# A change to a kernel

A Trainium2 kernel in raw Bass. Each change is traced through the code before it is run; then its result is given, and at the end why.

## The inputs

From the reference program:

~~~python
D_MODEL = 1024
BATCH = 1
SEQ = 1024
DEPTH = 1
DEC_BATCH = 8
DEC_SEQ = 1
PAST_LEN = 8192
PAGE_SIZE = 128
D_ATTN = D_MODEL // 2
D_CONV = D_MODEL // 2
N_HEADS = 8
HEAD_DIM = D_ATTN // N_HEADS
N_KV_HEADS = N_HEADS
N_IDX_HEADS = 8
IDX_DIM = 64
TOPK_MAX = 256
CONV_W = 31
N_BUCKETS = 32
MAX_DISTANCE = 128
Q_BLOCK = 128
EPS = 1e-6
D_IN_PROJ = 2 * D_ATTN + 2 * N_KV_HEADS * HEAD_DIM + N_IDX_HEADS * IDX_DIM + IDX_DIM + N_IDX_HEADS + 3 * D_CONV
kernel_name = "hymba_dsa_conformer_decode_step"
_drawn_inputs = setup_inputs
def setup_inputs(seed: int = 0) -> dict:
    key = jax.random.key(seed)
    ks = jax.random.split(key, 20)
    n_pages = PAST_LEN // PAGE_SIZE
    n_phys = (DEC_BATCH * n_pages * 5) // 4
    nrm = jax.random.normal
    f32 = jnp.float32
    x_prompt = nrm(ks[0], (BATCH, SEQ, D_MODEL), f32)
    x_sample = nrm(ks[1], (DEC_BATCH, DEC_SEQ, D_MODEL), f32)
    cache_k = nrm(ks[2], (DEPTH, n_phys, PAGE_SIZE, N_KV_HEADS, HEAD_DIM), f32)
    cache_v = nrm(ks[3], (DEPTH, n_phys, PAGE_SIZE, N_KV_HEADS, HEAD_DIM), f32)
    cache_k_idx = nrm(ks[4], (DEPTH, n_phys, PAGE_SIZE, IDX_DIM), f32)
    state_conv = 0.5 * nrm(ks[5], (DEPTH, DEC_BATCH, CONV_W - 1, D_CONV), f32)
    page_table = jax.random.permutation(ks[6], n_phys)[:DEC_BATCH * n_pages].reshape(DEC_BATCH, n_pages).astype(jnp.int32)
    rel_bias = 0.5 * nrm(ks[7], (N_BUCKETS, N_HEADS), f32)
    norm_g = 1.0 + 0.05 * nrm(ks[8], (DEPTH, D_MODEL), f32)
    w_in = nrm(ks[9], (DEPTH, D_MODEL, D_IN_PROJ), f32) * (D_MODEL ** -0.5)
    q_norm_g = 1.0 + 0.05 * nrm(ks[10], (DEPTH, HEAD_DIM), f32)
    k_norm_g = 1.0 + 0.05 * nrm(ks[11], (DEPTH, HEAD_DIM), f32)
    dw_w = nrm(ks[12], (DEPTH, CONV_W, D_CONV), f32) * (CONV_W ** -0.5)
    dw_b = 0.02 * nrm(ks[13], (DEPTH, D_CONV), f32)
    ln_g = 1.0 + 0.05 * nrm(ks[14], (DEPTH, D_CONV), f32)
    ln_b = 0.02 * nrm(ks[15], (DEPTH, D_CONV), f32)
    w_out = nrm(ks[16], (DEPTH, D_ATTN + D_CONV, D_MODEL), f32) * ((D_ATTN + D_CONV) ** -0.5)
    return {'x_prompt': x_prompt, 'x_sample': x_sample, 'cache_k': cache_k, 'cache_v': cache_v,
            'cache_k_idx': cache_k_idx, 'state_conv': state_conv, 'page_table': page_table,
            'rel_bias': rel_bias, 'norm_g': norm_g, 'w_in': w_in, 'q_norm_g': q_norm_g,
            'k_norm_g': k_norm_g, 'dw_w': dw_w, 'dw_b': dw_b, 'ln_g': ln_g, 'ln_b': ln_b,
            'w_out': w_out}
def setup_inputs(seed=0):
    import zlib
    import numpy as np
    out = dict(_drawn_inputs(seed))
    spreads = {}
    factors = {'rel_bias': 3.054, 'q_norm_g': 8.0, 'dw_b': 5.588, 'ln_g': 3.714, 'ln_b': 8.0}
    for name, (base, spread) in spreads.items():
        noise = np.random.default_rng([zlib.crc32(name.encode()), seed]).standard_normal(out[name].shape)
        drawn = base * np.exp(spread * noise) if base else spread * noise
        out[name] = jnp.asarray(drawn.astype(out[name].dtype))
    for name, factor in factors.items():
        out[name] = (out[name] * factor).astype(out[name].dtype)
    return out
~~~

## The kernel

This version passes the check below. Parts that the changes do not touch are left out, as marked.

~~~python
import concourse.bass as bass
from concourse import mybir
F32 = mybir.dt.float32
BF16 = mybir.dt.bfloat16
U16 = mybir.dt.uint16
U32 = mybir.dt.uint32
I32 = mybir.dt.int32
ALU = mybir.AluOpType
ACT = mybir.ActivationFunctionType
AXX = mybir.AxisListType.X
P = 128
D = 1024
KC = D // P
SEQ = 1024
NT = SEQ // P
# ... lines 16 to 26 left out
CW = 31
# ... lines 28 to 101 left out
        before = [(self.ds[u], self.n[u]) for u in self.units if self.n[u] and self.units[u] & self.units[unit]]
# ... lines 103 to 105 left out
    def full(self, tag):
        u, n = self.at[tag]
        return self.fs[u], n
# ... lines 109 to 115 left out
def build(nc, offs, x_prompt, x_sample, cache_k, cache_v, cache_ki, state_conv, page_table, rel_bias, norm_g,
# ... lines 117 to 168 left out
    gcT = sb("gcT", [P, 4, SEQ], F32, rGC)
# ... lines 170 to 175 left out
    conv = uT[:, :, CW - 1:CW - 1 + SEQ]
# ... lines 177 to 288 left out
    plan = PsumPlan(nc, units)
# ... lines 290 to 324 left out
    snew_ready = sem("snew_ready")
    drelu_done = sem("drelu_done")
    scd_out = [sem(f"scd_out{i}") for i in range(2)]
    sd_in = sem("sd_in")
    qz_ready = sem("qz_ready")
    relu_used = sem("relu_used")
    causal_done = sem("causal_done")
    masks_done = sem("masks_done")
    cand_ready = sem("cand_ready")
    act_counted = sem("act_counted")
    pool_step = sem("pool_step")
    ki_stored = sem("ki_stored")
    uzero_done = sem("uzero_done")
    last_rows_read = sem("last_rows_read")
    un_out = sem("un_out")
    u_done = sem("u_done")
    taps_done = sem("taps_done")
    chunk_out = sem("conv_chunk_out")
    chain_s = sem("dve_chain")
    zs_in = sem("zs_in")
    st_in = sem("st_in")
    d_step = {n: sem(f"d_{n}") for n in ("eqtot", "tot", "onehot", "idx", "isn", "bias", "u", "st", "cs", "ln", "lg", "negmax",
                                        "exp", "p", "mk", "rs", "mixa", "kuse")}
    kv_in = [sem(f"kv_in{i}") for i in range(3)]
    nmx_ready = sem("nmx_ready")
    exp_done = sem("exp_done")
    pv_done = sem("pv_done")
    at_ready = sem("at_ready")
    lnc = sem("ln_centered")
    lnq = sem("ln_squared")
    lnn = sem("ln_normed")
    lna = sem("ln_act")
    mixc_done = sem("mixc_done")
    x_again = [sem(f"x_again{i}") for i in range(2)]
    y_out = [sem(f"y_out{i}") for i in range(2)]
    NQ = [(g, t) for g in ("k", "q") for t in range(NT + 1)]
    SR = ["qi", "v", "ga"]
    TP3 = ROWS // 3
    PIECES = 12
    def piece_rows(m):
        a = m % 3 * TP3
        return a, min(TP3, SEQ - a)
    STEPS = [(i, h) for i in range(NT) for h in range(H)]
    IX = [(i, h) for i in range(2, NT) for h in range(H)]
# ... lines 369 to 379 stand in the diff
        return min(len(EV), (r + 1) * 9 // 10)
    def zn_stored(n):
        return 16 * sum(1 for j in range(n % 2, n + 1, 2) if NQ[j][0] == "k" or NQ[j][1] == NT)
    block = nc.Block()
    block.__enter__()
    @block.tensor
    def _(pe):
        seen = {}
        def wait(s, v):
            if seen.get(s.name, 0) < v:
                seen[s.name] = v
                pe.wait_ge(s, v)
        def begin(tag, unit):
            for s, v in plan.take(tag, unit):
                wait(s, v)
            return pt(tag)
        def mm(out, lhsT, rhs, start=True, stop=True):
            return nc.tensor.matmul(out, lhsT, rhs, start=start, stop=stop)
        def tr(out, in_, n=P):
            return nc.tensor.transpose(out, in_, ident[0:n, 0:n])
        wait(const_in, 16)
        for t in range(NT):
            wait(x_normed, t + 1)
            for half in range(2):
                o = begin(("xt", t, half), f"b{(2 * t + half) % 4}")
                for k in range(4):
                    last = tr(o[:, k * P:(k + 1) * P], xn[:, t, (4 * half + k) * P:(4 * half + k + 1) * P])
                last.then_inc(plan.fill_sem(("xt", t, half)), 1)
        wait(x_normed, NT + 1)
        o = begin(("xt", NT, 0), "b4")
        for k in range(KC):
            last = tr(o[:, k * NB:(k + 1) * NB], xs[:, k * P:(k + 1) * P], NB)
        last.then_inc(plan.fill_sem(("xt", NT, 0)), 1)
        wait(chan_in, 16 * 4)
        o = begin("chw", "b5")
        for c in range(4):
            last = tr(o[:, c * (CW + 3):(c + 1) * (CW + 3)], rows34[:, c * P:(c + 1) * P], CW + 3)
        last.then_inc(plan.fill_sem("chw"), 1)
        ring = [0]
        def natural(g, t):
            gi = ORDER.index(g)
            n = COLS[g][1]
            wait(w_in_sem[gi % 2], 16 * (gi // 2 + 1))
            for half in range(2 if t < NT else 1):
# ... lines 424 to 439 left out
        def back_to_rows(g):
# ... lines 441 to 443 left out
            for c in range(4):
                last = tr(o[0:NB, c * P:(c + 1) * P], sx[:, c, :])
            last.then_inc(plan.fill_sem(("z", g, NT)), 1)
        def ki_transpose(t):
            wait(*plan.drained(("z", "kw", t)))
            o = begin(("kt", t), f"b{4 + t % 2}")
            tr(o[:, 0:P], kiN[:, t, :, :].rearrange("p a d -> p (a d)")).then_inc(plan.fill_sem(("kt", t)), 1)
# ... lines 451 to 459 left out
        def last_rows(c):
            wait(u_done, 3 * c + 3)
            o = begin("cp", "b6") if c == 0 else pt("cp")
            last = tr(o[0:CW - 1, c * P:(c + 1) * P], uT[:, c, SEQ:SEQ + CW - 1])
# ... lines 464 to 470 left out
        for m in range(PIECES):
# ... lines 472 to 474 left out
            if m == 5:
                wait(d_step["u"], 1)
                o = begin("urow", "b7")
                for c in range(4):
                    last = tr(o[0:NB, c * P:(c + 1) * P], sT[:, 1, c, :])
# ... lines 480 to 538 left out
        for c in range(4):
            last = tr(o[:, c * NB:(c + 1) * NB], srow[:, c * P:(c + 1) * P], NB)
# ... lines 541 to 564 left out
        def norm_transpose(n):
            g, t = NQ[n]
            if t == NT:
                return
            wait(zn_ready, n + 1)
            o = begin(("tr", g, t), f"b{4 + n % 2}")
            for c in range(4):
                last = tr(o[:, c * P:(c + 1) * P], zN[:, n % 2, c * P:(c + 1) * P])
            last.then_inc(plan.fill_sem(("tr", g, t)), 1)
        def mean_of(tag, c_ap, n, unit, stat):
            o = begin((stat, tag), unit)
            for c in range(4):
                last = mm(o[:, 0:n], const("mean"), c_ap[:, c], c == 0, c == 3)
            last.then_inc(plan.fill_sem((stat, tag)), 1)
        def sl(half):
            return slice(half * 512, (half + 1) * 512)
        def row_variances(half):
            wait(lnq, half + 1)
            o = begin(("vc", half), f"b{6 + half}")
            for j in range(4):
                for c in range(4):
                    last = mm(o[:, j:j + 1], lnsq[:, c, j * P:(j + 1) * P], const("mean")[:, 0:1], c == 0, c == 3)
            last.then_inc(plan.fill_sem(("vc", half)), 1)
        def spread_rows(half):
            wait(d_step["rs"], 1)
            o = begin(("rs", half), f"b{6 + half}")
            for j in range(4):
                a = 4 * half + j
                last = mm(o[:, j * P:(j + 1) * P], rst[:, a:a + 1].broadcast_to([P, P]), ident)
            last.then_inc(plan.fill_sem(("rs", half)), 1)
        for n, (g, t) in enumerate(NQ):
            natural(g, t)
            if n == 2:
                equal_before()
            if n >= 3:
                norm_transpose(n - 3)
            if n == 3:
                chosen_before()
            if 5 <= n <= 8:
                for s in range(4 * (n - 5), 4 * (n - 4)):
                    rank_row(s)
            if 9 <= n <= 10:
                rank_pages(2 * (n - 9))
                rank_pages(2 * (n - 9) + 1)
            if n == 11:
# ... lines 610 to 618 stand in the diff
            norm_transpose(n)
        tcount = [0]
        def t_unit():
            tcount[0] += 1
            return f"b{4 + tcount[0] % 2}"
        def scores(n):
            i, h = STEPS[n]
            wait(qz_ready, len(IX) + n + 1)
            begin(("S", n), (("b0", "b2") if i < 4 else ("SA", "SB"))[n % 2])
            L = (i + 1) * P
            o = pair_of(("S", n), L)
            for a in range(0, L, 512):
                b = min(a + 512, L)
                last = mm(o[:, a:b], qz[:, h % 2, n // 2 % 2, :], kT[:, h // 2, a:b])
            last.then_inc(plan.fill_sem(("S", n)), 1)
        def probs_transpose(n):
            i, h = STEPS[n]
            wait(exp_done, n + 1)
            for grp in range(0, i + 1, 4):
                o = begin(("pt", n, grp), t_unit())
                for kb in range(grp, min(grp + 4, i + 1)):
                    last = tr(o[:, (kb - grp) * P:(kb - grp + 1) * P], Pm[n % 3][:, kb * P:(kb + 1) * P])
                last.then_inc(plan.fill_sem(("pt", n, grp)), 1)
        def values(n):
            i, h = STEPS[n]
            if h == 0:
                begin(("o", i), "b6")
            o = pt(("o", i))
            for grp in range(0, i + 1, 4):
                wait(*plan.drained(("pt", n, grp)))
            for kb in range(i + 1):
                last = mm(o[:, h * HD:(h + 1) * HD], PTs[:, n % 2, kb * P:(kb + 1) * P], V[:, kb, h * HD:(h + 1) * HD],
                          kb == 0, kb == i)
            if h == H - 1:
                last.then_inc(plan.fill_sem(("o", i)), 1)
            else:
                last.then_inc(pv_done, 1)
        def mix_transpose(i):
            wait(at_ready, i + 1)
            o = begin(("mt", i), t_unit())
            for c in range(4):
                last = tr(o[:, c * P:(c + 1) * P], attn[:, c * P:(c + 1) * P])
            last.then_inc(plan.fill_sem(("mt", i)), 1)
        def small_transposes(tag, src, sem_v, n_in, width):
            wait(*sem_v)
            o = begin(tag, "b7")
            for c in range(4):
                last = tr(o[:, c * width:(c + 1) * width], src[:, c * P:(c + 1) * P], n_in)
            last.then_inc(plan.fill_sem(tag), 1)
        def decode_piece(n):
# ... lines 669 to 688 left out
            if n == 34:
                wait(d_step["lg"], 1)
                o = begin("lt", "b7")
                for tl in range(2):
                    last = tr(o[0:64, tl * P:(tl + 1) * P], LG[:, tl].rearrange("p b h -> p (b h)"))
                last.then_inc(plan.fill_sem("lt"), 1)
            if n == 38:
                wait(d_step["p"], 1)
                o = begin("pT", "b7")
                for tl in range(2):
                    last = tr(o[:, tl * 64:(tl + 1) * 64], LT[:, tl * P:(tl + 1) * P], 64)
# ... lines 700 to 702 left out
                mm(o[0:NB, 0:8], const("s64t", 64), s64[:, 8:16]).then_inc(plan.fill_sem("pn"), 1)
            if 41 <= n < 49:
                b = n - 41
                wait(*plan.drained("pT"))
                o = begin(("pv", b), t_unit())
                for tl in range(2):
                    s = 16 + 2 * b + tl
                    wait(kv_in[s % 3], 16 * (s // 3 + 1))
                    last = mm(o[0:NB, :], Pn[:, tl, b * 8:b * 8 + 8], KVr[:, s % 3, :], tl == 0, tl == 1)
                last.then_inc(plan.fill_sem(("pv", b)), 1)
            if 42 <= n < 50:
                b = n - 42
                if b == 0:
                    begin("att", "b7")
                wait(d_step["mk"], b + 1)
                last = mm(pt("att")[0:NB, :], const("e8", NB)[:, b * 8:b * 8 + 8], mk[:, b % 2, :], b == 0, b == NB - 1)
                if b == NB - 1:
                    last.then_inc(plan.fill_sem("att"), 1)
            if n == 52:
                small_transposes("mixa", zsr[:, 2, :], (d_step["mixa"], 1), NB, NB)
        wo = W[:].rearrange("p a k n -> p (a k n)").rearrange("p (k n) -> p k n", n=D)
        def project(u, k, unit):
            t, half = Y[u]
            rows = P if t < NT else NB
            if k == 0:
                wait(wout_in, 16)
                wait(mixc_done, 3 if t == NT else 2)
                wait(*plan.drained("mixa" if t == NT else ("mt", t)))
                begin(("y", u), unit)
            if t == NT:
                m = mixS[:, k, :]
            elif k < 4:
                m = qT[:, k, t * P:(t + 1) * P]
            else:
                m = conv[:, k - 4, t * P:(t + 1) * P]
            last = mm(pt(("y", u))[0:rows, :], m, wo[:, k, sl(half)], k == 0, k == KC - 1)
            if k == KC - 1:
                last.then_inc(plan.fill_sem(("y", u)), 1)
        for n in range(len(STEPS) + 3):
            if n < len(STEPS):
                scores(n)
            if 2 <= n <= len(STEPS) + 1:
                probs_transpose(n - 2)
            if n >= 3:
# ... lines 747 to 753 stand in the diff
        for u in range(YEARLY, len(Y)):
            if Y[u] == (NT - 1, 0):
                mix_transpose(NT - 1)
            for k in range(KC):
                project(u, k, f"b{u % 4}")
    @block.scalar
    def _(act):
        def copy(out, in_, tag, scale=1.0, func=ACT.Copy):
            act.wait_ge(*plan.full(tag))
            nc.scalar.activation(out, in_, func, scale=scale).then_inc(plan.drain_sem(tag), 1)
        def x_out(t):
            for half in range(2):
                copy(xT[:, 4 * half:4 * half + 4, t * P:(t + 1) * P], pt(("xt", t, half)).rearrange("p (k n) -> p k n", k=4), ("xt", t, half))
        act.wait_ge(cleared, 1)
        for t in range(NT + 1):
            act.wait_ge(x_in[t], 16)
            src = xn[:, t, :] if t < NT else xs[:, :]
            n = P if t < NT else NB
            if t:
                act.wait_ge(x_sq, t)
            nc.scalar.activation(sqj[0:n, :], src, ACT.Square, accum_out=ss[0:n, t:t + 1]).then_inc(x_sq, 1)
            if t >= 5:
                x_out(t - 5)
        for t in range(4, NT):
            x_out(t)
        copy(xT[:, :, SEQ:ROWS], pt(("xt", NT, 0))[:, 0:KC * NB].rearrange("p (k n) -> p k n", k=KC), ("xt", NT, 0))
        copy(chw[:].rearrange("p c w -> p (c w)"), pt("chw")[:, 0:4 * (CW + 3)], "chw")
        def ki_out(t):
            copy(kiT[:, t * P:(t + 1) * P], pt(("kt", t))[:, 0:P], ("kt", t))
        for t in range(NT + 1):
            tag = ("z", "kw", t)
            act.wait_ge(*plan.full(tag))
            if t < NT:
                nc.scalar.activation(kiN[:, t], pt(tag)[:, 0:HD].unsqueeze(1).broadcast_to([P, 2, HD]), ACT.Copy)
                nc.scalar.activation(wI[:, t, :], pt(tag)[:, HD:HD + 8], ACT.Copy, scale=8 ** -0.5).then_inc(plan.drain_sem(tag), 1)
            else:
                nc.scalar.activation(kiS[:, :], pt(tag)[0:NB, 0:HD], ACT.Copy)
                nc.scalar.activation(wS[:, :], pt(tag)[0:NB, HD:HD + 8], ACT.Copy, scale=8 ** -0.5).then_inc(plan.drain_sem(tag), 1)
            if t >= 2:
                ki_out(t - 2)
        ki_out(NT - 1)
        for h in range(H):
            copy(tprow[:, h, :], pt(("tp", h))[:, 0:FW], ("tp", h))
# ... lines 797 to 885 left out
        def evacuate(g, m):
# ... lines 887 to 899 left out
            if g == "gc":
                a, n = piece_rows(m)
                piece_out(g, m, gcT[:, m // 3, a:a + n], sT[:, 3], ACT.Silu)
# ... lines 903 to 906 left out
            act.wait_ge(cand_ready, r + 1)
            for j, i in enumerate((7, 6, 2)):
                s = sc(i)
                last = nc.scalar.activation(sgj[:, j, 0:s.shape[1]], s, ACT.Sign, bias=candn[:, j:j + 1].bitcast(F32),
                                            accum_out=acnt[:, j:j + 1])
            last.then_inc(act_counted, 1)
            while ev < evacuated_after(r):
                evacuate(*EV[ev])
                ev += 1
        while ev < len(EV):
            evacuate(*EV[ev])
            ev += 1
        def norm_out(n):
            g, t = NQ[n]
            if t < NT:
                dst = kT if g == "k" else qT
                if n == NT + 1:
                    act.wait_ge(d_step["bias"], 1)
                    act.wait_ge(masks_done, 1)
                if n == NT + 5:
                    act.wait_ge(*plan.full(("vc", 1)))
                copy(dst[:, :, t * P:(t + 1) * P], pt(("tr", g, t)).rearrange("p (c n) -> p c n", c=4), ("tr", g, t),
                     scale=1.0 if g == "k" else HD ** -0.5)
        def squares(n, c_ap, sq_ap):
            act.wait_ge(lnc, n + 1)
            for c in range(4):
                last = nc.scalar.activation(sq_ap[:, c], c_ap[:, c], ACT.Square)
            last.then_inc(lnq, 1)
        def silus(n, c_ap):
            act.wait_ge(lnn, n + 1)
            for c in range(4):
                last = nc.scalar.activation(c_ap[:, c], c_ap[:, c], ACT.Silu, scale=chw[:, c, CW + 1:CW + 2], bias=chw[:, c, CW + 2:CW + 3])
            last.then_inc(lna, 1)
        def half_of(n):
            return conv[:, :, n * 512:(n + 1) * 512]
        for n, (g, t) in enumerate(NQ):
            act.wait_ge(*plan.full(("z", g, t)))
            if n:
                act.wait_ge(nsq_used, n)
            else:
                act.wait_ge(d_step["eqtot"], 1)
            r = P if t < NT else NB
            nc.scalar.activation(nsq[0:r, :], pt(("z", g, t))[0:r, :], ACT.Square).then_inc(nsq_done, 1)
            if n >= 3:
# ... lines 951 to 961 stand in the diff
            i, h = STEPS[n]
            L = (i + 1) * P
            act.wait_ge(nmx_ready, n + 1)
            nc.scalar.activation(Pm[n % 3][:, 0:L], Pm[n % 3][:, 0:L], ACT.Exp, bias=mx[:, n % 4, 1:2],
                                 accum_out=sums[:, n:n + 1]).then_inc(exp_done, 1)
        def probs_out(n):
            i, h = STEPS[n]
            for grp in range(0, i + 1, 4):
                w = min(4, i + 1 - grp) * P
                if n >= 2:
                    j = n - 2
                    if j % H == H - 1:
                        act.wait_ge(*plan.full(("o", j // H)))
                    else:
                        act.wait_ge(pv_done, j - j // H + 1)
                copy(PTs[:, n % 2, grp * P:grp * P + w], pt(("pt", n, grp))[:, 0:w], ("pt", n, grp))
        def mix_out(i):
            copy(qT[:, :, i * P:(i + 1) * P], pt(("mt", i)).rearrange("p (c n) -> p c n", c=4), ("mt", i))
        def flat(x):
            return x[:].rearrange("p c b -> p (c b)")
        def decode_piece(n):
            if n in (15, 16):
                half = n - 15
                copy(stT[:, :, half * 120:(half + 1) * 120], pt(("st", half))[:, 0:480].rearrange("p (c r) -> p c r", c=4), ("st", half))
            if n == 20:
                squares(2, cS, cSq)
            if n == 23:
                silus(2, cS)
            if n == 36:
                act.wait_ge(d_step["negmax"], 1)
                nc.scalar.activation(LT[:, :], LT[:, :], ACT.Exp, bias=s64[:, 3:4], accum_out=s64[:, 4:5]).then_inc(d_step["exp"], 1)
            if n == 39:
                copy(flat(Pn), pt("pT")[:, 0:P], "pT")
        for n in range(len(STEPS) + 2):
            if n % H == 6 and n > H:
                mix_out(n // H - 1)
            if n >= 2:
# ... lines 999 to 1005 stand in the diff
        steps = [0]
        vec = nc.vector
        def link(ins):
            steps[0] += 1
            ins.then_inc(chain_s, 1)
            v.wait_ge(chain_s, steps[0])
        def rsqrt(y, a, t):
            link(vec.tensor_scalar(y.bitcast(U32), a.bitcast(U32), 1, None, ALU.logical_shift_right))
            link(vec.tensor_scalar(y.bitcast(I32), y.bitcast(I32), -1.0, float(0x5f3759df), ALU.mult, ALU.add))
            for _ in range(3):
                link(vec.scalar_tensor_tensor(t, a, -0.5, y, ALU.mult, ALU.mult))
                link(vec.tensor_tensor(t, t, y, ALU.mult))
                link(vec.scalar_tensor_tensor(y, t, 1.5, y, ALU.add, ALU.mult))
        vec.memset(ss[:], 1.0).then_inc(cleared, 1)
        link(vec.memset(Qb[:].rearrange("p a b c d -> p (a b c d)"), 0.0))
        for j, i in enumerate((7, 6, 2)):
            link(vec.memset(halfn[:, j:j + 1], (i + 1) * P / 2.0))
        link(vec.memset(bit[:], 1 << 30))
        v.wait_ge(small_in, 16 * 6)
        for a, b in ((0, 2), (2, 5), (5, NT + 1)):
            v.wait_ge(x_sq, b)
            link(vec.tensor_scalar(ss[:, a:b], ss[:, a:b], 1.0 / D, EPS, ALU.mult, ALU.add))
            rsqrt(rst[:, a:b], ss[:, a:b], rtm[:, a:b])
            for t in range(a, b):
                r = P if t < NT else NB
                x = xn[:, t, :] if t < NT else xs[:, :]
                vec.scalar_tensor_tensor(x, x, rst[0:r, t:t + 1], gB[0:r, :], ALU.mult, ALU.mult).then_inc(x_normed, 1)
        v.wait_ge(pt_in, 32)
        link(vec.tensor_copy(pageF[:], pageI[:]))
        for ch in range(8):
            last = vec.tensor_scalar(pidx[:, ch, :], pageF[:], 8.0, float(ch), ALU.mult, ALU.add)
        last.then_inc(pidx_ready, 1)
        link(vec.tensor_copy(PTf[:, 0:4], ptN[:]))
        v.wait_ge(const_in, 16)
        link(vec.tensor_copy(PTf[:, 4:5], const("segbase")))
        v.wait_ge(*plan.drained(("z", "kw", NT)))
        vec.tensor_copy(wrep[:], wS[:, :].unsqueeze(1).broadcast_to([NB, 16, 8])).then_inc(wb_ready, 1)
        def cached_turn(n):
            for ch in range(4 * n, 4 * n + 4):
                v.wait_ge(cin_in[ch % 4], 16 * (ch // 4 + 1))
                if ch >= 4:
                    v.wait_ge(ct_used, ch - 3)
                vec.transpose(ct[:, ch % 4, :], cin[:, ch % 4, :]).then_inc(ct_ready, 1)
        cached_turn(0)
# ... lines 1050 to 1242 left out
        def norm(n):
# ... lines 1244 to 1252 left out
            if n >= 2:
                g2, t2 = NQ[n - 2]
                if t2 < NT:
                    v.wait_ge(*plan.full(("tr", g2, t2)))
                if g2 == "k" or t2 == NT:
                    v.wait_ge(zn_out[n % 2], zn_stored(n - 2))
            vec.tensor_tensor(o, z, nrs[0:r, :].unsqueeze(2).broadcast_to([r, H, HD]), ALU.mult).then_inc(plan.drain_sem(("z", g, t)), 1)
            v.wait_ge(*plan.drained(("z", g, t)))
            gain = gqB[0:r, 0 if g == "k" else 1, :].unsqueeze(1).broadcast_to([r, H, HD])
            vec.tensor_tensor(o, o, gain, ALU.mult).then_inc(zn_ready, 1)
        def center(n, tag, c_ap, w):
            v.wait_ge(*plan.full(("mn", tag)))
            m = pt(("mn", tag))[:, 0:w].unsqueeze(1).broadcast_to([P, 4, w])
            vec.tensor_tensor(c_ap, c_ap, m, ALU.subtract).then_inc(plan.drain_sem(("mn", tag)), 1)
            v.wait_ge(*plan.drained(("mn", tag)))
            vec.memset(dsc[:, 5:6], 0.0).then_inc(lnc, 1)
        def spread(tag, c_ap, w, r, t):
            v.wait_ge(*plan.full(("vr", tag)))
            vp = pt(("vr", tag))[:, 0:w]
            link(vec.tensor_scalar(vp, vp, EPS, None, ALU.add))
            rsqrt(r, vp, t)
            vec.tensor_tensor(c_ap, c_ap, r.unsqueeze(1).broadcast_to([P, 4, w]), ALU.mult).then_inc(plan.drain_sem(("vr", tag)), 1)
            v.wait_ge(*plan.drained(("vr", tag)))
            vec.memset(dsc[:, 6:7], 0.0).then_inc(lnn, 1)
        def gate(n, c_ap, g_ap, out):
            v.wait_ge(lna, n + 1)
            vec.tensor_tensor(out, c_ap, g_ap, ALU.mult).then_inc(mixc_done, 1)
        def half_of(x, n):
            return x[:, :, n * 512:(n + 1) * 512]
        for n in range(len(NQ)):
            norm(n)
            if 2 <= n <= 7:
                mask(n - 2)
            if n == 0:
                chosen()
            if n == 1:
                ranks()
            if 2 <= n <= 5:
                for s in range(4 * (n - 2), 4 * (n - 1)):
                    positions(s)
            if 6 <= n <= 7:
                pages(2 * (n - 6))
                pages(2 * (n - 6) + 1)
            if n == 7:
                addresses()
            if n == 8:
                for h in range(H):
                    key_bias(h)
# ... lines 1301 to 1307 stand in the diff
                    vec.tensor_scalar(ss[:, 4 * half:4 * half + 4], pt(tag)[:, 0:4], EPS, None, ALU.add).then_inc(plan.drain_sem(tag), 1)
# ... lines 1309 to 1315 stand in the diff
                    vec.tensor_tensor(c_ap, c_ap, pt(("rs", half)).unsqueeze(1).broadcast_to([P, 4, 512]), ALU.mult) \
# ... lines 1317 to 1324 stand in the diff
                link(vec.memset(s64[:], 0.0))
                link(vec.tensor_tensor(zsr[:, 3, :], zsr[:, 0, :], zsr[:, 1, :], ALU.mult))
                v.wait_ge(own_bias_in, 16)
                link(vec.reduce_sum(pn8[:, 0:8], zsr[:, 3, :].rearrange("p (h d) -> p h d", h=H), AXX))
                vec.scalar_tensor_tensor(pn8[:, 0:8], pn8[:, 0:8], HD ** -0.5, rb0[:, :], ALU.mult, ALU.add).then_inc(d_step["ln"], 1)
            if n == 17:
                for half in range(2):
                    v.wait_ge(*plan.drained(("st", half)))
                for c in range(4):
                    sp = stP[:].rearrange("p (b w) -> p b w", b=NB)
                    link(vec.tensor_tensor(sp, stT[:, c, :].rearrange("p (b w) -> p b w", b=NB),
                                           chw[:, c, 0:CW - 1].unsqueeze(1).broadcast_to([P, NB, CW - 1]), ALU.mult))
                    link(vec.reduce_sum(cS[:, c, :], sp, AXX))
                    link(vec.scalar_tensor_tensor(cS[:, c, :], sT[:, 1, c, :], chw[:, c, CW - 1:CW], cS[:, c, :], ALU.mult, ALU.add))
                    last = vec.tensor_scalar(cS[:, c, :], cS[:, c, :], chw[:, c, CW:CW + 1], None, ALU.add)
                    if c < 3:
                        link(last)
                last.then_inc(d_step["cs"], 1)
            if n == 19:
                center(2, "s", cS[:], NB)
            if n == 22:
                spread("s", cS[:], NB, rS[:, 0, :], rS[:, 1, :])
            if n == 24:
                gate(2, cS[:], sT[:, 3], mixS[:, 4:8, :])
            if 23 <= n < 31:
                b = n - 23
                for tl in range(2):
                    s = 2 * b + tl
                    v.wait_ge(*plan.full(("qb", b)))
                    v.wait_ge(kv_in[s % 3], 16 * (s // 3 + 1))
                    vec.tensor_tensor(prod[:], KVr[:, s % 3, :], pt(("qb", b)), ALU.mult).then_inc(d_step["kuse"], 1)
                    v.wait_ge(d_step["kuse"], s + 1)
                    last = vec.reduce_sum(LG[:, tl, b, :], prod[:].rearrange("p (h d) -> p h d", h=H), AXX)
                    if tl == 1:
                        last.then_inc(plan.drain_sem(("qb", b)), 1)
                        v.wait_ge(*plan.drained(("qb", b)))
                    else:
                        link(last)
            if n == 31:
                vec.scalar_tensor_tensor(LG[:].rearrange("p t b h -> p (t b h)"), LG[:].rearrange("p t b h -> p (t b h)"), HD ** -0.5,
                                         LB[:].rearrange("p t b h -> p (t b h)"), ALU.mult, ALU.add).then_inc(d_step["lg"], 1)
                v.wait_ge(*plan.full("isn"))
                vec.tensor_copy(s64[:, 0:1], pt("isn")[0:64, 0:1]).then_inc(plan.drain_sem("isn"), 1)
            if n == 32:
# ... lines 1369 to 1405 left out
                vec.memset(dsc[:, 4:5], 0.0).then_inc(d_step["mk"], 1)
            if n == 50:
                v.wait_ge(*plan.full("att"))
                vec.tensor_tensor(zsr[:, 2, :], zsr[:, 2, :], pt("att")[0:NB, :], ALU.add).then_inc(plan.drain_sem("att"), 1)
                v.wait_ge(*plan.drained("att"))
                vec.memset(dsc[:, 7:8], 0.0).then_inc(d_step["mixa"], 1)
            if n == 53:
                v.wait_ge(*plan.full("mixa"))
                vec.tensor_tensor(mixS[:, 0:4, :].rearrange("p c b -> p (c b)"), pt("mixa")[:, 0:32], sT[:, 2].rearrange("p c b -> p (c b)"),
                                  ALU.mult).then_inc(plan.drain_sem("mixa"), 1)
        def attn_out(i):
            link(vec.reciprocal(rs8[:], sums[:, i * H:(i + 1) * H]))
            v.wait_ge(*plan.full(("o", i)))
            if i >= 1:
                v.wait_ge(*plan.full(("mt", i - 1)))
            vec.tensor_tensor(attn[:].rearrange("p (h d) -> p h d", h=H), pt(("o", i)).rearrange("p (h d) -> p h d", h=H),
                              rs8[:].unsqueeze(2).broadcast_to([P, H, HD]), ALU.mult).then_inc(plan.drain_sem(("o", i)), 1)
            v.wait_ge(*plan.drained(("o", i)))
            vec.tensor_tensor(attn[:], attn[:], GA[:, i, :], ALU.mult).then_inc(at_ready, 1)
        def residual(u):
            t, half = Y[u]
            r = P if t < NT else NB
            v.wait_ge(x_again[u % 2], 16 * (u // 2 + 1))
            v.wait_ge(*plan.full(("y", u)))
            vec.tensor_tensor(GA[0:r, u % 2, :], GA[0:r, u % 2, :], pt(("y", u))[0:r, :], ALU.add).then_inc(plan.drain_sem(("y", u)), 1)
        for m in range(PIECES - 4, PIECES):
            v.wait_ge(*plan.drained(("zt", "gc", m)))
        v.wait_ge(zn_out[0], zn_stored(16))
        v.wait_ge(zn_out[1], zn_stored(17))
        v.wait_ge(tp_in, 16)
        for n, (i, h) in enumerate(STEPS):
            L = (i + 1) * P
            bw = min(BAND, L)
            m = sc(i) if i >= 2 else (cmask[:, P:2 * P] if i == 0 else cmask)
            if h == 3 and i >= 1:
                v.wait_ge(exp_done, i * H)
                attn_out(i - 1)
            v.wait_ge(*plan.full(("S", n)))
            s = pair_of(("S", n), L)
            link(vec.tensor_tensor(s[:, L - bw:L], s[:, L - bw:L], TP[:, h, BAND - bw:BAND], ALU.add))
            if n >= 3:
                i3 = STEPS[n - 3][0]
                v.wait_ge(*plan.full(("pt", n - 3, i3 // 4 * 4)))
            vec.tensor_tensor_reduce(out=Pm[n % 3][:, 0:L], in0=s, in1=m, scale=1.0, scalar=-3.0e38, op0=ALU.add, op1=ALU.max,
# ... lines 1450 to 1456 stand in the diff
        attn_out(NT - 1)
        for u in range(YEARLY, len(Y)):
            residual(u)
    @block.gpsimd
    def _(g):
        pool = nc.gpsimd
        pool.memset(qz[:].rearrange("p a b n -> p (a b n)"), 0.0).then_inc(pool_step, 1)
        pool.memset(uT[:, :, 0:CW - 1], 0.0).then_inc(uzero_done, 1)
        g.wait_ge(pidx_ready, 1)
        pages_ap = cache_ki.rearrange("a n (c k) d -> (a n c) (k d)", c=8)
        def load_cached(n):
            for ch in range(4 * n, 4 * n + 4):
                if n == 0:
                    for t in range(NT):
                        for half in range(2):
                            g.wait_ge(*plan.full(("xt", t, half)))
                else:
                    g.wait_ge(ct_ready, ch - 3)
                pool.indirect_dma_start(out=cin[:, ch % 4, :], out_offset=None, in_=pages_ap,
                                        in_offset=bass.IndirectOffsetOnAxis(ap=pidx[:, ch % 8, ch // 8:ch // 8 + 1], axis=0),
                                        bounds_check=NPHYS * 8 - 1, oob_is_err=False).then_inc(cin_in[ch % 4], 16)
        def loaded(n):
            for k in range(4):
                g.wait_ge(cin_in[k], 16 * n)
        load_cached(0)
        load_cached(1)
        loaded(2)
        for m in range(PIECES):
            a, n = piece_rows(m)
            g.wait_ge(*plan.drained(("zt", "glua", m)))
            g.wait_ge(*plan.drained(("zt", "glub", m)))
            d = uT[:, m // 3, CW - 1 + a:CW - 1 + a + n]
            pool.tensor_tensor(d, d, glua_r[:, m % 2, 0:n], ALU.mult).then_inc(u_done, 1)
        g.wait_ge(u_done, PIECES)
        for n in range(2, 8):
            load_cached(n)
        loaded(8)
        pool.memset(cmask, 0.0).then_inc(pool_step, 1)
        g.wait_ge(pool_step, 2)
        pool.affine_select(out=cmask[:, P:2 * P], in_=cmask[:, P:2 * P], compare_op=ALU.is_ge, fill=MASKED, base=0,
                           pattern=[[-1, P]], channel_multiplier=1).then_inc(pool_step, 1)
        for i in range(2, NT):
            g.wait_ge(relu_used, (i - 1) * H)
            d = sc(i)[:, i * P:(i + 1) * P]
            pool.affine_select(out=d, in_=d, compare_op=ALU.is_ge, fill=NEG, base=0, pattern=[[-1, P]],
                               channel_multiplier=1).then_inc(causal_done, 1)
        g.wait_ge(masks_done, 1)
        pool.memset(qz[:].rearrange("p a b n -> p (a b n)"), 0.0).then_inc(pool_step, 1)
        g.wait_ge(pool_step, 4)
        def gather(s):
            src = cache_k if s < 16 else cache_v
            col = (s % 2) * 8 + (s % 16) // 2
            if s == 0:
                g.wait_ge(d_step["idx"], 1)
                for k in range(2):
                    g.wait_ge(zn_out[k], zn_stored(16 + k))
            if 3 <= s < 19:
                g.wait_ge(d_step["kuse"], s - 2)
            elif s >= 19:
                g.wait_ge(*plan.full(("pv", (s - 19) // 2)))
            pool.indirect_dma_start(out=KVr[:, s % 3, :], out_offset=None, in_=src.rearrange("a n k h d -> (a n k) (h d)"),
                                    in_offset=bass.IndirectOffsetOnAxis(ap=idx[:, col:col + 1], axis=0),
                                    bounds_check=NPHYS * PAGE - 1, oob_is_err=False).then_inc(kv_in[s % 3], 16)
        gathered = 0
        for n, (i, h) in enumerate(STEPS):
            r = 64 * (h % 2)
            if h == 0:
                g.wait_ge(*plan.drained(("tr", "q", i)))
            if n >= 4:
                g.wait_ge(*plan.full(("S", n - 4)))
            pool.tensor_copy(qz[r:r + 64, h % 2, n // 2 % 2, :], qT[r:r + 64, h // 2, i * P:(i + 1) * P]).then_inc(qz_ready, 1)
            new = [s for s in range(gathered, 32) if GATHER_AT[s] <= n]
            if new:
                g.wait_ge(qz_ready, len(IX) + n + 1)
            for s in new:
                gather(s)
            for s in new:
                g.wait_ge(kv_in[s % 3], 16 * (s // 3 + 1))
            gathered += len(new)
    @block.sync
    def _(sp):
        nstore = [0]
        def keep(dst, src):
            sp.dma_start(dst, src).then_inc(store, 16)
            nstore[0] += 1
        for t in range(2):
            sp.dma_start(xn[:, t, :], x_prompt[0, t * P:(t + 1) * P, :]).then_inc(x_in[t], 16)
        sp.dma_start(gB[:, :], norm_g[0:1, :].broadcast_to([P, D])).then_inc(small_in, 16)
        sp.dma_start(rb[:, :], rel_bias).then_inc(small_in, 16)
        sp.dma_start(gqB[:, 0, :], kg[0:1, :].broadcast_to([P, HD])).then_inc(small_in, 16)
        sp.dma_start(gqB[:, 1, :], qg[0:1, :].broadcast_to([P, HD])).then_inc(small_in, 16)
        sp.dma_start(oneh[:, :], consts[0:NBK, offs["onehot"][0]:offs["onehot"][0] + FW]).then_inc(small_in, 16)
        sp.dma_start(selnew[:, :], consts[0:NB, NC:NC + P]).then_inc(small_in, 16)
        sp.dma_start(Cc[:, :], consts[:, 0:NC]).then_inc(const_in, 16)
        for t in range(2, NT):
            sp.dma_start(xn[:, t, :], x_prompt[0, t * P:(t + 1) * P, :]).then_inc(x_in[t], 16)
        sp.dma_start(xs[:, :], x_sample[:, 0, :]).then_inc(x_in[NT], 16)
        for j, src in enumerate((dw_w[0], dw_b, ln_g, ln_b)):
            dst = rows34[0:CW, :] if j == 0 else rows34[CW + j - 1:CW + j, :]
            sp.dma_start(dst, src).then_inc(chan_in, 16)
        def load_w(gi):
            g = ORDER[gi]
            a, n = COLS[g]
# ... lines 1560 to 1674 left out
~~~

## The check

Each version is built for the chip and then run in the instruction-level simulator with its race detector on. The run must end, and the outputs must be finite and agree with the reference within bounds. A version can fail by a data race, a semaphore race, a deadlock, NaN or inf, wrong values, a read of memory that it has not written, or a refusal by the build. The simulator fills memory that was never written with NaN and refuses most reads of bytes that still belong to an earlier tile. The race detector takes semaphore waits and drains, with what follows from them, as order. Queue order serves between TensorE's matmuls and transposes, except in the row-tile case below; on another engine it does not order a compute instruction's write after an earlier compute instruction's read, whatever the distance. It also counts as data races, when nothing orders them, two engines on one PSUM bank and 32-partition quadrant, reads included; two matmuls from different row tiles of one tiling mode into one bank and quadrant; and two Pool instructions in which different Q7 cores both read or both write the same 16 partitions, the cores being counted from each operand's start partition. A wait on an engine's compute instruction covers its earlier compute instructions. Most reads of SBUF or PSUM bytes last written under another tensor's name are refused, padding included.

## Change 1, to the kernel above

~~~diff
--- before.py
+++ after.py
@@ -369,11 +369,12 @@
     EV = [("v", m) for m in range(9)] + [("ga", m) for m in range(9)] + [("gc", m) for m in range(PIECES)]
     BITS = 31
     NTAP = 4 * CW
+    LEAD = 8
     Y = [(t, half) for t in [0, 1, NT] + list(range(2, NT)) for half in range(2)]
     YEARLY = 4
     Y_FROM, Y_RATE = 20, 3
     Y_ADD = [Y_FROM + (8 * u + 7) // Y_RATE + 1 for u in range(YEARLY)]
-    GATHER_AT = [11, 11, 11] + [24 + (s - 3) // 2 for s in range(3, 19)] + [42 + (s - 19) // 2 for s in range(19, 32)]
+    GATHER_AT = [3, 3, 3] + [24 - LEAD + (s - 3) // 2 for s in range(3, 19)] + [42 - LEAD + (s - 19) // 2 for s in range(19, 32)]
     def cached_before(n):
         return min(8, (n + 1) // 5)
     def evacuated_after(r):
@@ -610,9 +611,9 @@
                 wait(chunk_out, 4)
                 mean_of(0, conv[:, :, sl(0)], 512, "b6", "mn")
                 mean_of(1, conv[:, :, sl(1)], 512, "b7", "mn")
-            if n in (12, 14):
-                row_variances((n - 12) // 2)
-            if n == 15:
+            if n in (13, 15):
+                row_variances((n - 13) // 2)
+            if n == 16:
                 spread_rows(0)
                 spread_rows(1)
         for n in range(len(NQ) - 3, len(NQ)):
@@ -747,7 +748,7 @@
                 values(n - 3)
             if n % H == 5 and n > H:
                 mix_transpose(n // H - 1)
-            decode_piece(n)
+            decode_piece(n + LEAD)
             for q in range(Y_RATE * (n - Y_FROM), Y_RATE * (n - Y_FROM + 1)):
                 if 0 <= q < KC * YEARLY:
                     project(q // KC, q % KC, f"b{1 + 2 * (q // KC % 2)}")
@@ -951,11 +952,11 @@
                 norm_out(n - 3)
             if n == 10:
                 squares(0, half_of(0), lnsq)
-            if n == 12:
+            if n == 13:
                 act.wait_ge(*plan.full(("vc", 0)))
                 squares(1, half_of(1), lnsq)
-            if 14 <= n <= 15:
-                silus(n - 14, half_of(n - 14))
+            if 15 <= n <= 16:
+                silus(n - 15, half_of(n - 15))
         for n in range(len(NQ) - 3, len(NQ)):
             norm_out(n)
         def exps(n):
@@ -999,7 +1000,7 @@
                 probs_out(n - 2)
             if n < len(STEPS):
                 exps(n)
-            decode_piece(n)
+            decode_piece(n + LEAD)
         mix_out(NT - 1)
     @block.vector
     def _(v):
@@ -1301,7 +1302,7 @@
             if n == 9:
                 center(0, 0, half_of(conv, 0), 512)
                 center(1, 1, half_of(conv, 1), 512)
-            if n == 12:
+            if n == 13:
                 for half in range(2):
                     tag = ("vc", half)
                     v.wait_ge(*plan.full(tag))
@@ -1309,7 +1310,7 @@
                     v.wait_ge(*plan.drained(tag))
                 rsqrt(rst[:, 0:8], ss[:, 0:8], rtm[:, 0:8])
                 vec.memset(dsc[:, 4:5], 0.0).then_inc(d_step["rs"], 1)
-            if n == 13:
+            if n == 14:
                 for half in range(2):
                     c_ap = half_of(conv, half)
                     v.wait_ge(*plan.full(("rs", half)))
@@ -1317,8 +1318,8 @@
                         .then_inc(plan.drain_sem(("rs", half)), 1)
                     v.wait_ge(*plan.drained(("rs", half)))
                     vec.memset(dsc[:, 6:7], 0.0).then_inc(lnn, 1)
-            if 15 <= n <= 16:
-                gate(n - 15, half_of(conv, n - 15), half_of(gcT, n - 15), half_of(conv, n - 15))
+            if 16 <= n <= 17:
+                gate(n - 16, half_of(conv, n - 16), half_of(gcT, n - 16), half_of(conv, n - 16))
         def decode_piece(n):
             if n == 11:
                 v.wait_ge(zs_in, 16 * 3)
@@ -1450,7 +1451,7 @@
                                      accum_out=mx[:, n % 4, 0:1]).then_inc(plan.drain_sem(("S", n)), 1)
             v.wait_ge(*plan.drained(("S", n)))
             vec.tensor_scalar(mx[:, n % 4, 1:2], mx[:, n % 4, 0:1], -1.0, None, ALU.mult).then_inc(nmx_ready, 1)
-            decode_piece(n)
+            decode_piece(n + LEAD)
             if n in Y_ADD:
                 residual(Y_ADD.index(n))
         v.wait_ge(exp_done, len(STEPS))
~~~

### Trace

1. The diff, in order.
- Constants: `LEAD = 8`. `GATHER_AT` moves from 11, 24.., 42.. to 3, 16.., 34... This touches `KVr`, `kv_in`, and the waits on `kuse` and `pv`.
- TensorE, `NQ` loop: `row_variances` moves from n = 12, 14 to 13, 15, and `spread_rows` from 15 to 16 (banks b6, b7; `lnq`, `rs`).
- TensorE, steps: `decode_piece(n + LEAD)`.
- ScalarE: `squares(1)` moves 12→13, `silus` moves 14–15→15–16, and `decode_piece` is led by 8.
- VectorE: variance step 12→13, spread multiply 13→14, gates 15–16→16–17, and `decode_piece` is led by 8.

2. Are any pieces or gates lost?
- The lowest visible piece on ScalarE and VectorE is 15 and 11. With the lead the loops begin at piece 8, and TensorE runs to 66 + 8 = 74. Piece 53, the last visible, falls at n = 45.
- `NQ` holds 18 entries (n = 0..17), so `gate(1)` at n = 17 runs. `mixc_done` still reaches 2, then 3 with `gate(2)` at piece 24 (n = 16).
- The first `project`, at n = 20, waits for 2. No trip is dropped.

3. Can the shifted normalisation deadlock? In order:
- ScalarE n = 10 gives `lnq` = 1.
- TensorE n = 13 runs `natural(13)`, `norm_transpose(10)` (needs `zn_ready` 11) and then `row_variances(0)`, whose bank b6 was freed by `center` at VectorE n = 9.
- ScalarE n = 13 waits for `("vc", 0)`, and `squares(1)` raises `lnq` to 2.
- TensorE n = 15 runs `norm_transpose(12)` (needs `norm(12)`) and `row_variances(1)`.
- VectorE n = 13 has finished `norm(13)` before it waits for both `vc` tags, so `z` 13 is already drained.

4. The second half:
- VectorE n = 13 raises `rs`. TensorE n = 16 runs `norm_transpose(13)`, which needs `zn_ready` 14 from `norm(13)`, then both spreads.
- VectorE n = 14 has drained `z` 14 before it waits for them. ScalarE n = 15 and 16 take `lnn` 1 and 2.
- VectorE n = 16 and 17 gate on `lna` 1 and 2. `norm(16)` and `norm(17)` need ScalarE's Squares at n = 16 and 17, which open those trips, and ScalarE reaches them because `lnn` 1 and 2 both come from VectorE n = 14.
- The chain has no cycle in the printed lines.

5. Does `lnsq` meet an early overwrite? `norm_out(13)` runs at ScalarE n = 16 behind `act.wait_ge(*plan.full(("vc", 1)))`, filled at TensorE n = 15. `squares(1)` still waits for `("vc", 0)`. Both remain closed.

6. PSUM under the lead. The shift is 8 = H, so every piece keeps its head phase: `pv` pieces 41–48 fall at n = 33–40, with `mix_transpose` at n = 37 where it was at 45. The visible b7 uses keep their mutual order. `plan.take` supplies drain waits for any new neighbour. The pieces newly inside the `project` window (n = 20–30) are 31–38. Their visible units are b7; lines 669–688 are left out.

7. Do the later gathers still match their consumers?
- s = 3, 4 at n = 16 wait for `kuse` 1, 2, made at piece 23 (n = 15).
- s = 17, 18 at n = 23 wait for `kuse` 15, 16, made at piece 30 (n = 22).
- s = 19 at n = 34 waits for full `("pv", 0)`, piece 41 (n = 33). TensorE's piece 42 (n = 34) needs s = 18 and 19. GpSimd at n = 34 needs only `S` 30 first.
- s = 31 at n = 40 waits for `("pv", 6)`, piece 47 (n = 39).
All close.

8. The first gathers, s = 0, 1, 2, now at n = 3. What orders them? For n ≥ 4 there was `g.wait_ge(*plan.full(("S", n - 4)))`. At the old n = 11 that was `S` 7. TensorE reaches `scores(7)` only after its tail `norm_transpose` calls, and S 7 reuses the bank of S 5, drained by VectorE inside its step loop. So the old gathers followed every `NQ`-phase read on TensorE and VectorE. At n = 3 the condition `if n >= 4` is false, and that order is gone.

9. What remains at n = 3:
- `drained(("tr", "q", 0))`, which is `norm_out(9)` on ScalarE at n = 12, and GpSimd's own `qz_ready`.
- `d_step["idx"]`.
- `zn_out[0]` ≥ `zn_stored(16)` = 5 × 16 = 80, from n = 0, 2, 4, 6, 8.
- `zn_out[1]` ≥ `zn_stored(17)` = 80, from n = 1, 3, 5, 7 and 17. The store of n = 17 follows `zn_ready` 18, so `norm(17)` has finished.

10. Which reads escape those waits?
- `zN[:, 0]` for n = 16 (q, t = 7) is not stored. Its reader is TensorE's tail `norm_transpose(16)`. `norm(17)` waits only for `full(("tr", "q", 6))`, which is entry 15. So `zn_out` says nothing about that read.
- `gate(1)` at VectorE n = 17 comes after `norm(17)` in the queue, reads `gcT`, and is now one trip later. No wait of the gather covers it.

11. Does `KVr` lie over either? The declarations of `KVr` and `zN` are left out. The printed evidence is the wait inside `gather` at `s == 0` on both `zn_out` semaphores. These count stores whose source is `zN`, and the gather's only SBUF write is `KVr`, so the wait points to shared bytes. If the sharing includes slot 0, the DMA write and TensorE's read of entry 16 are unordered. If it is slot 1 alone, the wait suffices: entry 15's transpose precedes `norm(17)`, and entry 17's store is counted. As the Trainium skill's DMA page says, ordering comes from completion semaphores awaited before issue, and here none names `tr` 16.

12. Other early writers: `stT` at ScalarE n = 7, `stP` and `cS` at VectorE n = 9, `prod` at n = 15. All follow filled scores, hence TensorE's tail and VectorE's gates. Their placements are left out, but the `NQ`-phase reads named in step 10 are behind them. The sample loads for piece 11 (n = 3) are awaited by `zs_in` 48.

13. Weighing. Arithmetic, counters, banks and the led pieces hold together. The riskiest access is the write of `KVr` by gathers 0–2 at n = 3, stripped of the `S` wait. The only wait that replaces it covers `zN` slot 1 but not the last transpose of slot 0, nor `gate(1)`. The overlap itself is unseen and rests on the printed `zn_out` wait, so the forecast is a data race, held with moderate confidence against a pass.

Verdict before the run: it fails with a data race (chance of passing: 44 in 100).

### Result

The version failed with a data race.

~~~text
RaceCondition: Single-core race (core 0)
WRITE(KVr_94) without proper synchronization with prior op READ(zN_85) which is PE instruction #1221, but this WRITE is only synchronized with PE instructions through #1220. The current op is SDMA packets on SWDGE queue 0 (qPoolDynamic) engines 0,1,2,3,4,5,6,7,8,9,10,11,12,13,14,15 (#32 on engine 0).
Prior Instruction I-1768 :  PE Matmult wait:S[psum_drained_b4]>=21 out=[dt.float32@ps_set+2048:[[4096, 128], [1, 128]]] in=[dt.float32@Cc_120_set:[[600, 128], [1, 128]], dt.float32@zN_85_set:[[1024, 128], [1, 128]]] start_tensor_calc=True stop_tensor_calc=True is_transpose=True tile_size=(128, 128) tile_position=(0, 0) 
Current Instruction I-8030 :  PL DMACopy out=[dt.float32@KVr_94_set:[[1536, 128], [1, 512]]] in=[dt.float32@in_cache_k_set:[[512, 81920], [1, 512]], dt.uint32@idx_158_set:[[16, 128], [1, 1]], R[Pool_val_81919_8028]] queue=qPoolDynamic mode=Copy oob_is_err=False cce_op=AluOpType.bypass single_packet=False ant_dge_precooked=False  update:S[kv_in0]+=16
~~~

## Trying a fix

Step 10 found it: PE #1221 is the tail `norm_transpose(16)` reading `zN_85`, slot 0; I-8030 is the gather into `KVr_94` on `kv_in0`, ordered through #1220. The `s == 0` wait must also cover that transpose and `gate(1)`; `drained(("S", 0))` covers both.

~~~diff
--- before.py
+++ after.py
@@ -1510,4 +1510,5 @@
             if s == 0:
                 g.wait_ge(d_step["idx"], 1)
+                g.wait_ge(*plan.drained(("S", 0)))
                 for k in range(2):
                     g.wait_ge(zn_out[k], zn_stored(16 + k))
~~~

VectorE drains `S` 0 after `gate(1)` and after TensorE filled it, which follows every tail transpose. GpSimd has already issued its `qz` copies 0 to 3, and VectorE's step 0 needs no gather, so no cycle arises. LEAD and `GATHER_AT` stay. The remaining risk is a second race from the earlier decode pieces or loads, whose placements and waits are partly left out. Chance of passing: 77 in 100.

The patched version passed the check.

The run bears out that step 10's read of entry 16 is now ordered before the gathers; the patched version was not run on a chip. It cures the race with more order than needed: gathers 0 to 2 give up their overlap with score 0 and VectorE's step 0 up to that drain. "must also cover that transpose and `gate(1)`" is half shown: no message names `gate(1)`, and no printed line puts `KVr` over `gcT`. A wait on `plan.full(("tr", "q", NT - 1))` at the same place would reach the reported read with less order.

## Why change 1 failed

The deciding rule: a DMA write into bytes that TensorE still reads needs a semaphore chain that reaches that read. The Trainium skill's overview page supports it, since engines are ordered only by semaphores; the message shows the missing link. Before the change the wait on score 7 at n = 11 stood in that place, because scores follow the tail `norm_transpose` calls in TensorE's queue. A chip could be harmed, since new cache rows could reach a late transpose of q; not run.

The trace in hindsight. Steps 8 to 10 hold and decided it: the `n >= 4` wait is absent at n = 3, and the `zn_out` counts hold no store of entry 16.

Step 11 rested on left-out declarations; its doubt is settled, since `KVr` overlaps `zN` and the read is of slot 0. Step 10's second doubt, `gate(1)` reading `gcT`, stays unsettled: the message does not name it, and the patched version orders it too. Steps 6 and 12 also leaned on left-out lines; the patched version keeps those shifts and passed.

To carry over. When a gather or other DMA into reused memory is issued earlier in a loop with guarded waits, check which waits the new trip skips, and match the remaining ones against every reader of the old bytes, including a reader whose entry is never stored.
